# A change to a kernel

A Trainium2 kernel in raw Bass. Each change is traced through the code before it is run; then its result is given, and at the end why.

## The inputs

From the reference program:

~~~python
D_MODEL = 1024
BATCH = 1
SEQ = 512
DEPTH = 1
DEC_BATCH = 8
DEC_SEQ = 4
PAST_LEN = 2048
PAGE_SIZE = 128
N_HEADS = 8
HEAD_DIM = 64
D_ATTN = N_HEADS * HEAD_DIM
MOBA_BLOCK = 256
MOBA_TOPK = 3
Q_BLOCK = 128
N_GROUPS = 8
D_SGU = 512
GROUP_DIM = D_SGU // N_GROUPS
CHUNK = 128
N_BUCKETS = 32
MAX_DISTANCE = 128
EPS = 1e-6
LN_EPS = 1e-5
SPLIT_POINTS = (D_ATTN, 2 * D_ATTN, 3 * D_ATTN, 4 * D_ATTN, 4 * D_ATTN + D_SGU, 4 * D_ATTN + 2 * D_SGU, 4 * D_ATTN + 3 * D_SGU, 4 * D_ATTN + 3 * D_SGU + D_MODEL)
D_IN_PROJ = 4 * D_ATTN + 3 * D_SGU + 2 * D_MODEL
kernel_name = 'hybrid_moba_gmlp_decode_step'
_drawn_inputs = setup_inputs
def setup_inputs(seed: int = 0) -> dict:
    key = jax.random.key(seed)
    ks = jax.random.split(key, 18)
    n_pages = PAST_LEN // PAGE_SIZE
    n_used = DEC_BATCH * n_pages
    n_phys = (5 * n_used) // 4
    nrm = jax.random.normal
    f32 = jnp.float32
    x_prompt = nrm(ks[0], (BATCH, SEQ, D_MODEL), f32)
    x_sample = nrm(ks[1], (DEC_BATCH, DEC_SEQ, D_MODEL), f32)
    cache_k = nrm(ks[2], (DEPTH, n_phys, PAGE_SIZE, N_HEADS, HEAD_DIM), f32)
    cache_v = nrm(ks[3], (DEPTH, n_phys, PAGE_SIZE, N_HEADS, HEAD_DIM), f32)
    page_table = jax.random.permutation(ks[4], n_phys)[:n_used].reshape(DEC_BATCH, n_pages).astype(jnp.int32)
    rel_bias = 0.5 * nrm(ks[5], (N_BUCKETS, N_HEADS), f32)
    norm_g = 1.0 + 0.1 * nrm(ks[6], (DEPTH, D_MODEL), f32)
    w_in = nrm(ks[7], (DEPTH, D_MODEL, D_IN_PROJ), f32) * D_MODEL ** -0.5
    sgu_ln_g = 1.0 + 0.1 * nrm(ks[8], (DEPTH, D_SGU), f32)
    sgu_ln_b = 0.02 * nrm(ks[9], (DEPTH, D_SGU), f32)
    w_s = nrm(ks[10], (DEPTH, N_GROUPS, CHUNK, CHUNK), f32) * CHUNK ** -0.5
    b_s = 1.0 + 0.1 * nrm(ks[11], (DEPTH, N_GROUPS, CHUNK), f32)
    w_pa = nrm(ks[12], (DEPTH, D_ATTN, D_MODEL), f32) * D_ATTN ** -0.5
    w_pb = nrm(ks[13], (DEPTH, D_SGU, D_MODEL), f32) * D_SGU ** -0.5
    w_o = nrm(ks[14], (DEPTH, D_MODEL, D_MODEL), f32) * D_MODEL ** -0.5
    final_norm_g = 1.0 + 0.1 * nrm(ks[15], (D_MODEL,), f32)
    return {'x_prompt': x_prompt, 'x_sample': x_sample, 'cache_k': cache_k, 'cache_v': cache_v,
            'page_table': page_table, 'rel_bias': rel_bias, 'norm_g': norm_g, 'w_in': w_in,
            'sgu_ln_g': sgu_ln_g, 'sgu_ln_b': sgu_ln_b, 'w_s': w_s, 'b_s': b_s,
            'w_pa': w_pa, 'w_pb': w_pb, 'w_o': w_o, 'final_norm_g': final_norm_g}
def setup_inputs(seed=0):
    import zlib
    import numpy as np
    out = dict(_drawn_inputs(seed))
    spreads = {}
    factors = {'cache_k': 3.185, 'cache_v': 2.94, 'sgu_ln_b': 2.893, 'b_s': 2.74}
    for name, (base, spread) in spreads.items():
        noise = np.random.default_rng([zlib.crc32(name.encode()), seed]).standard_normal(out[name].shape)
        drawn = base * np.exp(spread * noise) if base else spread * noise
        out[name] = jnp.asarray(drawn.astype(out[name].dtype))
    for name, factor in factors.items():
        out[name] = (out[name] * factor).astype(out[name].dtype)
    return out
~~~

## The kernel

This version passes the check below. Parts that the changes do not touch are left out, as marked.

~~~python
import math
from contextlib import ExitStack
import numpy as np
import concourse.bass as bass
from concourse import mybir
F32 = mybir.dt.float32
F32R = mybir.dt.float32r
I32 = mybir.dt.int32
ALU = mybir.AluOpType
ACT = mybir.ActivationFunctionType
AX = mybir.AxisListType
P = 128
DM = 1024
SEQ = 512
NB = 8
TD = 4
NSR = NB * TD
ROWS = SEQ + NSR
HALF = ROWS // 2
KC = DM // P
NH = 8
HD = 64
DA = NH * HD
PAIRS = DA // P
PAST = 2048
PG = 128
NPG = PAST // PG
PAGES = NB * NPG
TOPK = 3
NBUCK = 32
MAXD = 128
EPS = 1e-6
LN_EPS = 1e-5
UNIT = 8.0
NEG = -1e30
GELU_C = math.sqrt(2.0 / math.pi)
GELU_S = math.sqrt(0.044715)
VLEN = 384
KR = 4
VR_ = 4
KB = 8
N_QKV = 12
T_GA, T_GMA, T_GV, T_GU, T_GB, T_GMB, T_PB, T_PA, T_WO = 12, 16, 24, 28, 32, 36, 44, 48, 52
COLUMN = (list(range(0, 12)) + list(range(12, 16)) + list(range(28, 36)) + list(range(20, 24))
          + list(range(16, 20)) + list(range(24, 28)) + list(range(36, 44)))
N_TILES = 60
GA, GB, GMA, GU, GV, GMB = 0, 4, 8, 16, 20, 16
PIECES = [(2 * i, 2 * i + 1) for i in range(6)] + [(12,), (13,), (14,), (15,)]
MIXED = [0, 2, 1, 3, 4, 6, 5, 7]
LAG = 24
CLOSE = {27: 130, 28: 134, 29: 135, 30: 136, 31: 137}
STEPS = 144
PLACE = [0 if q % 2 == 0 and q <= 24 or q == 28 else 1 if q <= 9 else 2 if q <= 23 else 3 + (q - 25) % 4 for q in range(32)]
BLOCKS = [(c, ys) for c in range(PAIRS) for ys in ((0, 1), (2,), (3,))]
def block_at(t):
    if t % 16 in (5, 10, 15) and 5 <= t < 16 * PAIRS:
        return 3 * (t // 16) + t % 16 // 5 - 1
    return None
def parts(i):
    ys = BLOCKS[i][1]
    starts = [0, P] if len(ys) == 2 else [0]
    return [(x, y, o, (y + 1) * P) for x, (y, o) in enumerate(zip(ys, starts))], sum(y + 1 for y in ys) * P
def parts_before(i):
    return sum(2 * len(ys) for _, ys in BLOCKS[:i])
def bucket(d):
    d = max(int(d), 0)
    if d < NBUCK // 2:
        return d
    half = NBUCK // 2
    return min(half + int(math.log(d / half) / math.log(MAXD / half) * (NBUCK - half)), NBUCK - 1)
def onehot(dists):
    e = np.zeros((NBUCK, len(dists)), np.float32)
    for n, d in enumerate(dists):
        e[bucket(d), n] += UNIT
        e[NBUCK - 1, n] -= UNIT
    return e
C_ID, C_OVER, C_TOTAL, C_SUM, C_OWN, C_BLK, C_DIAG, C_TRI = 0, 128, 256, 384, 416, 420, 424, 425
C_COLS = 489
I_E15, I_ELOC, I_EVEC, I_VMASK = 0, 512, 640, 1024
I_COLS = 1408
T_TRIL, T_REP, T_DIAG = 0, 128, 160
T_COLS = 192
def constants():
    c = np.zeros((P, C_COLS + NB * 32), np.float32)
    row, col = np.arange(P)[:, None], np.arange(P)[None, :]
    blk = row % 32 // 8
    result = 8 * (row // 32) + row % 8
    c[:, C_ID:C_ID + P] = np.eye(P)
    c[:, C_OVER:C_OVER + P] = result == result.T
    c[:, C_TOTAL:C_TOTAL + P] = result == col % 32
# ... lines 91 to 100 left out
    c[:, C_COLS:] = m.reshape(P, NB * 32)
    i = np.zeros((NBUCK, I_COLS), np.float32)
    for t in range(TD):
        i[:, I_E15 + t * P:I_E15 + (t + 1) * P] = onehot([P + t - j for j in range(P)])
        i[:, I_ELOC + t * 32:I_ELOC + (t + 1) * 32] = onehot([t - j for _ in range(NB) for j in range(TD)])
    i[:, I_EVEC:I_EVEC + VLEN] = onehot([u - P for u in range(VLEN)])
    i[:, I_VMASK:I_VMASK + VLEN] = np.where(np.arange(VLEN) < P, NEG, 0.0)
    s = np.zeros((P, T_COLS), np.float32)
    s[:, T_TRIL:T_TRIL + P] = row <= col
    s[:, T_REP:T_REP + 32] = row == np.arange(32)[None, :] % TD
    s[0:32, T_DIAG:T_DIAG + 32] = np.arange(32)[:, None] // TD == np.arange(32)[None, :] // TD
    return c, i, s
def matmuls_before(n):
    if n <= T_PB:
        return 2 * n
    return 2 * T_PB + 4 * min(n - T_PB, 8) + 2 * max(n - T_WO, 0)
def evictions_before(n):
    return min(n, T_PB) + max(n - T_WO, 0)
def values_step(q):
    return CLOSE.get(q, 4 * q + LAG)
def value_place(q):
    same = [p for p in range(q) if PLACE[p] == PLACE[q]]
    return PLACE[q], len(same) + 1, same[-1] if same else None
def first_of(q):
    return 8 * (q // 2) + q % 2
def load_step(q):
    first = {1: 8, 11: 64, 25: 113, 26: 115, 27: 117}
    return first[q] if q in first else values_step(value_place(q)[2])
def gate_step(b):
    return 16 * b + 18 if b < NB - 1 else 129
def exp_step(b):
    return 16 * b + 20 if b < NB - 1 else 130
def probs_step(b):
    return 16 * b + 22 if b < NB - 1 else 132
def sum_step(b):
    return 16 * b + 24 if b < NB - 1 else 135
def scale_step(b):
    return 16 * b + 37 if b < NB - 2 else 131 if b < NB - 1 else 138
def out_step_of(b):
    return 16 * b + 44 if b < NB - 2 else 132 if b < NB - 1 else 139
def sample_at(t, step):
    for b in range(NB):
        if step(b) == t:
            return b
    return None
LAST = [4, 0, 1, 2, 3]
def mix_tile(n):
    return (n - T_PB) % 4
def unit_of(u):
    n, w = T_PA + u // 4, u % 4
    return (n, w % 2, w // 2) if n == T_WO - 1 else (n, w // 2, w % 2)
def mix_column(t, x):
    return 4 * (t // 2) + 2 * x + t % 2
def build(nc, x_p, x_s, cache_k, cache_v, page_table, rel_bias, norm_g, w_in, ln_g, ln_b, w_s, b_s, w_pa, w_pb,
          w_o, fin_g, cst, ini, sgc, y_p, y_s, k_p, v_p, k_s, v_s, sgu_s):
    with ExitStack() as ctx:
        top = [(nc.sbuf_base + 31) // 32 * 32]
        def at(name, shape, dt, offset):
            return nc.alloc_sbuf_tensor_at(name, shape, dt, offset=offset)
        def sb(name, shape, dt=F32):
            size = 4 * int(np.prod(shape[1:]))
            off = top[0]
            top[0] += (size + 31) // 32 * 32
            return at(name, shape, dt, off)
        def sem(name):
            return ctx.enter_context(nc.semaphore(name))
        x_at = top[0]
        XH = sb("XH", [P, KC, ROWS], F32R)
        XL = sb("XL", [P, KC, ROWS], F32R)
        wraw_at = top[0]
        WRAW = sb("WRAW", [P, 2, KC, 2 * P])
        wh_at = top[0]
        WH = sb("WH", [P, 2, KC, P], F32R)
        wl_at = top[0]
        WL = sb("WL", [P, 2, KC, P], F32R)
        kv_at = top[0]
        KRAW = sb("KRAW", [P, KR, DA])
        KT = sb("KT", [P, KB, DA])
        v_at = top[0]
        VRAW = sb("VRAW", [P, VR_, DA])
        qk_at = top[0]
        QT = sb("QT", [P, PAIRS, ROWS])
        KTS = sb("KTS", [P, PAIRS, ROWS])
        VROW = sb("VROW", [P, 4, DA])
        TPH = sb("TPH", [P, NH, 2 * P])
        APX = sb("APX", [P, 2, SEQ])
        APT = sb("APT", [P, 2, SEQ])
        g_at = top[0]
        G = sb("G", [P, 24, ROWS])
        TG = sb("TG", [P, ROWS])
        CST = sb("CST", [P, C_COLS])
        PTB = sb("PTB", [1, PAGES], I32)
        QR = sb("QR", [P, 16, NSR])
        QW = sb("QW", [P, 16, 32])
        LOCS = sb("LOCS", [P, NB, 32])
        B15 = sb("B15", [P, 32])
        VS = sb("VS", [P, DA])
        SC = sb("SC", [P, 4 * P])
        PT = sb("PT", [P, 4, P])
        SCL = sb("SCL", [P, 32])
        PLT = sb("PLT", [P, 32])
        OTS = sb("OTS", [P, P])
        KP = sb("KP", [P, 8])
        R = sb("R", [P, 40])
        GS = sb("GS", [P, 40])
# ... lines 206 to 208 left out
        BMX = at("BMX", [P, 32], F32, bmx_at)
        RANK = sb("RANK", [P, 8])
        SEL = sb("SEL", [P, 8])
        M1 = sb("M1", [P, 1])
        NEGM = sb("NEGM", [P, 1])
        L2 = sb("L2", [P, 2])
        RL = sb("RL", [P, 1])
        LMX0 = sb("LMX0", [P, NB])
        LMX = sb("LMX", [P, NB])
        SS = sb("SS", [P, 16])
        MS = sb("MS", [P, 16])
        RSTD = sb("RSTD", [P, 8])
        NHALF = sb("NHALF", [P, 1])
        NMX = sb("NMX", [P, 4])
        PLS = sb("PLS", [P, 4])
        assert top[0] <= nc.sbuf_usable_end, (top[0], nc.sbuf_usable_end)
        o = g_at
        XR = at("XR", [P, 5, DM], F32, o); o += 5 * DM * 4
        GBC = at("GBC", [P, DM], F32, o); o += DM * 4
        JUNK = at("JUNK", [P, DM], F32, o); o += DM * 4
        INI = at("INI", [NBUCK, I_COLS], F32, o); o += I_COLS * 4
        TAB = at("TAB", [NBUCK, NH], F32, o); o += NH * 4
        TB = at("TB", [NBUCK, TD, P], F32, o); o += TD * P * 4
        VEC = at("VEC", [NH, VLEN], F32, o); o += VLEN * 4
        GROW = at("GROW", [P, DM // 4], F32, o); o += DM
        ONE = at("ONE", [P, P], F32, o); o += P * 4
        assert o <= g_at + 24 * ROWS * 4
        RS = at("RS", [P, 4, 4, P], F32, g_at + GB * ROWS * 4)
        QC = at("QC", [P, NB, PAIRS, 32], F32, g_at + GV * ROWS * 4)
        LOCM = at("LOCM", [P, NB * 32], F32, g_at + GV * ROWS * 4 + NB * DA)
        BW = at("BW", [P, 4, 32], F32, g_at + GV * ROWS * 4 + NB * DA + NB * 128)
        VT = at("VT", [P, 2, ROWS], F32, g_at + GMA * ROWS * 4)
        RSS = at("RSS", [NSR, 4, P], F32, g_at + (GMA + 2) * ROWS * 4)
        o = qk_at
        YBH = at("YBH", [P, PAIRS, ROWS], F32R, o); o += PAIRS * ROWS * 4
        YBL = at("YBL", [P, PAIRS, ROWS], F32R, o); o += PAIRS * ROWS * 4
        mh_at = o
        VEX = at("VEX", [P, 12, DA], F32, o)
        VN = at("VN", [P, 4, DA], F32, o); o += 4 * DA * 4
        VNS = at("VNS", [NSR, DA], F32, o); o += DA * 4
        WSR = at("WSR", [P, NH, P], F32, o); o += NH * P * 4
        TZ = at("TZ", [P, 2, PAIRS, P], F32, o - NH * P * 4)
        WST = at("WST", [P, NH, P], F32, o); o += NH * P * 4
        WSB = at("WSB", [NSR, NH, NSR], F32, o); o += NH * NSR * 4
        LNG = at("LNG", [P, DA], F32, mh_at - PAIRS * ROWS * 4)
        LNB = at("LNB", [P, DA], F32, mh_at - PAIRS * ROWS * 4 + DA * 4)
        BSB = at("BSB", [P, PAIRS, P], F32, o)
        SGC = at("SGC", [P, T_COLS], F32, o); o += PAIRS * P * 4
        BST = at("BST", [P, 2, 8], F32, o); o += 64
        TG2 = at("TG2", [P, ROWS], F32, o); o += ROWS * 4
        assert o <= g_at, (o, g_at)
        VP = [VRAW[:], at("VGU", [P, 4, DA], F32, g_at + GU * ROWS * 4)[:], at("VQT", [P, 4, DA], F32, qk_at)[:]] + [VEX[:, 4 * x:4 * x + 4] for x in range(3)]
        assert mh_at + 12 * DA * 4 <= g_at
        MH = at("MH", [P, KC, ROWS], F32R, mh_at)
        ML = at("ML", [P, KC, ROWS], F32R, kv_at)
        assert kv_at + 4 * KC * ROWS <= v_at
        FX = [at(f"FX{r}", [P, DM], F32, (x_at + 8704 + 4096 * r) if r < 2 else (x_at + 17408 + 8704 + 4096 * (r - 2)) if r < 4 else v_at)
              for r in range(5)]
        FG = at("FG", [P, DM], F32, v_at + 4096)
        FJ = at("FJ", [P, DM], F32, g_at + GMB * ROWS * 4)
        PS = at("PS", [P, 2, 512], F32, g_at + (GMB + 2) * ROWS * 4)
        WO = [at(f"WO{i}", [P, 4, 512], F32, o) for i, o in enumerate((wraw_at, wraw_at + KC * 2 * P * 4, g_at + GA * ROWS * 4, g_at + GB * ROWS * 4))]
        OH = [at(f"OH{i}", [P, 2, 512], F32R, o) for i, o in enumerate((wh_at, wh_at + 4096, x_at, x_at + 4096))]
        OL = [at(f"OL{i}", [P, 2, 512], F32R, o) for i, o in enumerate((wl_at, wl_at + 4096, x_at + 17408, x_at + 17408 + 4096))]
        BK = [ctx.enter_context(nc.psum_tensor(f"BK{i}", [P, 512], F32)) for i in range(8)]
        SCB, OUT = [BK[4], BK[2]], BK[5]
        MB = [BK[0], BK[1], BK[6], BK[7]]
        OB = [[BK[2], BK[3], BK[4], BK[5]], MB]
        TX = [BK[i] for i in (4, 5, 6, 7, 3, 1, 4, 5, 6, 7)]
        EARLY = [[BK[0], BK[1]], [BK[2], BK[3]]]
        IDN = CST[:, C_ID:C_ID + P]
        OVER, TOTAL = CST[:, C_OVER:C_OVER + P], CST[:, C_TOTAL:C_TOTAL + P]
        TRI = CST[:, C_TRI:C_TRI + 64].rearrange("p (n m) -> p n m", n=8)
        vec_d = nc.dram_tensor("vec_scratch", [NH, VLEN], F32, kind="Internal").ap()
        x_ld = [sem(f"x_ld{r}") for r in range(5)]
        id_ld, cst_ld, ini_ld, pt_ld, g_ld, w0_ld = (sem(n) for n in ("id_ld", "cst_ld", "ini_ld", "pt_ld", "g_ld", "w0_ld"))
        gbc_pe, gbc_ok = sem("gbc_pe"), sem("gbc_ok")
        w_ld = [sem("w_ld0"), sem("w_ld1")]
        k_ld = [sem(f"k_ld{i}") for i in range(KR)]
        v_ld = [sem(f"v_ld{i}") for i in range(6)]
        zero_ok, ss_ok, ms_ok, rstd_ok, xn_ok = sem("zero_ok"), sem("ss_ok"), sem("ms_ok"), sem("rstd_ok"), sem("xn_ok")
        xt_pe, xt_hi, xt_lo = sem("xt_pe"), sem("xt_hi"), sem("xt_lo")
        tb_ok, tab_pe, tab_ok, vec_st, tph_ld = sem("tb_ok"), sem("tab_pe"), sem("tab_ok"), sem("vec_st"), sem("tph_ld")
        w_hi, w_lo, pj = sem("w_hi"), sem("w_lo"), sem("pj")
        pj_ev = [sem("pj_ev0"), sem("pj_ev1")]
        mb_ev = [sem(f"mb_ev{i}") for i in range(4)]
        rows_pe, rs_ev, rs_st, qc_ok = sem("rows_pe"), sem("rs_ev"), sem("rs_st"), sem("qc_ok")
        loc_pe, loc_ok, lmx_pe, lmx_ok = sem("loc_pe"), sem("loc_ok"), sem("lmx_pe"), sem("lmx_ok")
        kt_ok, sc_pe, qr_pe, qr_ok, qw_ok, bw_ok = sem("kt_ok"), sem("sc_pe"), sem("qr_pe"), sem("qr_ok"), sem("qw_ok"), sem("bw_ok")
        r_ok, gm_pe, gm_ev, eb_ok, ex_ok = sem("r_ok"), sem("gm_pe"), sem("gm_ev"), sem("eb_ok"), sem("ex_ok")
        pt_pe, pt_ok, pl_ok, lm_pe, rl_ok = sem("pt_pe"), sem("pt_ok"), sem("pl_ok"), sem("lm_pe"), sem("rl_ok")
        pv_pe, lv_pe, ots_ok, ot_pe, ot_ev = sem("pv_pe"), sem("lv_pe"), sem("ots_ok"), sem("ot_pe"), sem("ot_ev")
        ps_pe, pm_ok, ae_ok, ap_ok, at_pe = sem("ps_pe"), sem("pm_ok"), sem("ae_ok"), sem("ap_ok"), sem("at_pe")
        a0_ok, a1_ok, av_pe, av_ev = sem("a0_ok"), sem("a1_ok"), sem("av_pe"), sem("av_ev")
        tg_ok, ge_act, ge_dve, ug_ok = sem("tg_ok"), sem("ge_act"), sem("ge_dve"), sem("ug_ok")
        sgw_ld, ln_ld, bs_ld = sem("sgw_ld"), sem("ln_ld"), sem("bs_ld")
        wst_pe, wst_ok, wsb_pe, wsb_ok = sem("wst_pe"), sem("wst_ok"), sem("wsb_pe"), sem("wsb_ok")
        vr_pe, vr_ev, var_ok, vrs_ok, vn_ok, sgu_st = (sem(n) for n in ("vr_pe", "vr_ev", "var_ok", "vrs_ok", "vn_ok", "sgu_st"))
        z_pe, z_ev, yb_ok, ybh_ok, ybl_ok = sem("z_pe"), sem("z_ev"), sem("yb_ok"), sem("ybh_ok"), sem("ybl_ok")
        yah_ok, yal_ok = sem("yah_ok"), sem("yal_ok")
        mix_ok, mx_hi, mx_lo = sem("mix_ok"), sem("mx_hi"), sem("mx_lo")
        fx_ld, fg_ld, h_ok, fsa_ok, fma_ok, fss_ok, fms_ok, frs_ok, fg_ok, fya_ok, fy_ok, y_st = (sem(n) for n in (
            "fx_ld", "fg_ld", "h_ok", "fsa_ok", "fma_ok", "fss_ok", "fms_ok", "frs_ok", "fg_ok", "fya_ok", "fy_ok", "y_st"))
        ya_st = sem("ya_st")
        wt_pe, op_pe, so_pe, ps_ok, sr_pe = sem("wt_pe"), sem("op_pe"), sem("so_pe"), sem("ps_ok"), sem("sr_pe")
        wo_ld = [sem(f"wo_ld{i}") for i in range(4)]
        dchain = sem("dchain")
        def wait(eng, s, v):
            if v > 0:
                eng.wait_ge(s, v)
        def w_need(m):
            return sum(32 if T_PB <= 2 * i < T_WO else 16 for i in range(m % 2, m + 1, 2))
        block = ctx.enter_context(nc.Block())
        @block.sync
        def _(sp):
            def load_w(m):
                if m < T_WO // 2 + 2:
                    wait(sp, w_lo, 2 * m - 2)
                slot = m % 2
                if 2 * m >= T_WO:
                    cb, kh = (m - T_WO // 2) // 2, m % 2
                    sp.dma_start(WO[m - T_WO // 2][:], w_o[0, kh * 512:(kh + 1) * 512, cb * 512:(cb + 1) * 512].rearrange("(k p) n -> p k n", p=P)
                                 ).then_inc(wo_ld[m - T_WO // 2], 16)
                elif 2 * m >= T_PB:
                    src = w_pb if 2 * m < T_PA else w_pa
                    for x in range(2):
                        c = m % 2 * 4 * P + x * 2 * P
                        sp.dma_start(WRAW[:, slot, 4 * x:4 * x + 4, :],
                                     src[0, :, c:c + 2 * P].rearrange("(k p) n -> p k n", p=P)).then_inc(w_ld[slot], 16)
                else:
                    c = COLUMN[2 * m] * P
                    sp.dma_start(WRAW[:, slot], w_in[0, :, c:c + 2 * P].rearrange("(k p) n -> p k n", p=P)).then_inc(w_ld[slot], 16)
            def load_x(r):
                sp.dma_start(XR[:, r, :], x_p[0, r * P:(r + 1) * P, :]).then_inc(x_ld[r], 16)
# ... lines 343 to 352 left out
            load_w(1)
            sp.dma_start(INI[:], ini).then_inc(ini_ld, 16)
            sp.dma_start(TAB[:], rel_bias).then_inc(ini_ld, 16)
            sp.dma_start(CST[:, P:], cst[:, P:C_COLS]).then_inc(cst_ld, 16)
            sp.dma_start(LOCM[:], cst[:, C_COLS:]).then_inc(cst_ld, 16)
            sp.dma_start(PTB[:], page_table.rearrange("(a b) n -> a (b n)", a=1)).then_inc(pt_ld, 16)
            k_regs = [sp.alloc_register(f"k_page{j}") for j in range(4)]
            v_regs = [sp.alloc_register(f"v_page{j}") for j in range(4)]
            def load_k(i):
                if i % 4 == 0:
                    sp.load(k_regs, PTB[0:1, first_of(i // 4):first_of(i // 4) + 7:2])
                wait(sp, kt_ok, i - KR + 1)
                page = sp.snap(k_regs[i % 4], min_val=0, max_val=cache_k.shape[1] - 1)
                sp.dma_start(KRAW[:, i % KR, :], cache_k[0, bass.ds(page, 1)].rearrange("a p h d -> (a p) (h d)")).then_inc(k_ld[i % KR], 16)
            def load_v(q):
                place, _, prior = value_place(q)
                sp.load(v_regs, PTB[0:1, first_of(q):first_of(q) + 7:2])
                if prior is not None:
                    sp.wait_ge(pv_pe, prior + 1)
                elif place == 1:
                    sp.wait_ge(tph_ld, 16)
                    sp.wait_ge(lmx_ok, 1)
                elif place == 2:
                    sp.wait_ge(ps_pe, len(BLOCKS))
                elif place == 3:
                    sp.wait_ge(yb_ok, 5)
                    sp.wait_ge(sgu_st, 16)
                for j in range(4):
                    page = sp.snap(v_regs[j], min_val=0, max_val=cache_v.shape[1] - 1)
                    sp.dma_start(VP[place][j:P:4], cache_v[0, bass.ds(page, 1)].rearrange("a (b t) h d -> (a t) b (h d)", b=4)
                                 ).then_inc(v_ld[place], 16)
            for m in range(2, 8):
                load_w(m)
                if m == 3:
                    sp.wait_ge(pt_ld, 16)
                    for i in range(KR):
                        load_k(i)
                if m == 4:
                    load_v(0)
            for t in range(STEPS):
                if t + KR < PAGES:
                    load_k(t + KR)
                if t % 8 == 2:
                    load_w(8 + t // 8)
                for q in range(1, PAGES // 4):
                    if load_step(q) == t:
                        load_v(q)
                if t == 134:
                    sp.wait_ge(pj, matmuls_before(T_PB))
                    for r in range(4):
                        sp.dma_start(FX[r][:], x_p[0, r * P:(r + 1) * P, :]).then_inc(fx_ld, 16)
                if t == 72:
                    sp.wait_ge(av_ev, len(BLOCKS))
                    sp.dma_start(SGC[:], sgc).then_inc(sgw_ld, 16)
                    sp.dma_start(WSR[:], w_s[0].rearrange("g t s -> t g s")).then_inc(sgw_ld, 16)
                    sp.dma_start(LNG[:], bass.AP(ln_g.tensor, ln_g.offset, [[0, P], [1, DA]])).then_inc(ln_ld, 16)
                    sp.dma_start(LNB[:], bass.AP(ln_b.tensor, ln_b.offset, [[0, P], [1, DA]])).then_inc(ln_ld, 16)
                if t == 92:
                    sp.wait_ge(wsb_ok, 1)
                    for e in range(2):
                        sp.dma_start(BSB[e * HD:(e + 1) * HD], bass.AP(b_s.tensor, b_s.offset + e * P, [[0, HD], [2 * P, PAIRS], [1, P]])).then_inc(bs_ld, 16)
            for m in range(26, N_TILES // 2):
                if m == 28:
                    sp.wait_ge(yal_ok, 2)
                load_w(m)
                if m == 26:
                    sp.wait_ge(pv_pe, PAGES // 4)
                    sp.dma_start(FX[4][0:NSR, :], x_s.rearrange("b t d -> (b t) d")).then_inc(fx_ld, 16)
                    sp.dma_start(FG[:], bass.AP(fin_g.tensor, fin_g.offset, [[0, P], [1, DM]])).then_inc(fg_ld, 16)
            sp.wait_ge(fy_ok, 1)
            sp.dma_start(y_s.rearrange("b t d -> (b t) d"), FX[4][0:NSR, :]).then_inc(y_st, 16)
            for r in range(4):
                if r < 3:
                    sp.wait_ge(fya_ok, r + 1)
                    sp.dma_start(y_p[0, r * P:(r + 1) * P, 0:512], FX[r][:, 0:512]).then_inc(y_st, 16)
                sp.wait_ge(fy_ok, r + 2)
                sp.dma_start(y_p[0, r * P:(r + 1) * P, 512:DM], FX[r][:, 512:DM]).then_inc(y_st, 16)
            sp.wait_ge(ya_st, 16)
            sp.wait_ge(y_st, 16 * 8)
            sp.wait_ge(sgu_st, 16)
            sp.wait_ge(rs_st, 16 * 16)
        @block.tensor
        def _(pe):
# ... lines 436 to 467 left out
            def run(g, steps=99):
                for _ in range(steps):
                    if next(g, 0) == 0:
                        break
            def warm(count, bank=0):
                for _ in range(count):
                    mm(BK[bank][:, 0:256], VS[:, 0:P], VS[:, 0:256], start=True, stop=True)
# ... lines 475 to 535 left out
            turn_x(8)
            turn_x(9)
            run(early(0, 1))
            run(early(1, 1))
            for n in range(2, N_QKV):
                first = half(n, 0)
                run(first)
                if n == 3:
                    pe.wait_ge(tb_ok, 1)
                    for t in range(TD):
                        mm(BK[2][:, 0:P], TB[:, t, :], INI[:, I_E15 + t * P:I_E15 + (t + 1) * P], start=(t == 0), stop=(t == 3))
                    for t in range(TD):
                        mm(BK[3][:, 0:32], TB[:, t, :], INI[:, I_ELOC + t * 32:I_ELOC + (t + 1) * 32], start=(t == 0), stop=(t == 3))
                    mm(BK[3][0:NH, 64:64 + VLEN], TAB[:], INI[:, I_EVEC:I_EVEC + VLEN], start=True, stop=True).then_inc(tab_pe, 1)
                if n - 1 >= 4:
                    rows(n - 1)
                if n == 5:
                    for x in range(4):
                        for b in range(4):
                            last = mm(BK[2][32 * b:32 * b + 32, x * P:(x + 1) * P], IDN[:, 32 * x:32 * x + 32], QT[:, :, SEQ:ROWS], start=True, stop=True)
                    last.then_inc(qr_pe, 1)
                if n == 9:
                    pe.wait_ge(qc_ok, 4)
                    pe.wait_ge(tab_ok, 1)
                    for b in range(NB):
                        for c in range(PAIRS):
                            last = mm(BK[3][32 * c:32 * c + 32, b * 32:(b + 1) * 32], QC[:, b, c, :], KTS[:, c, SEQ:ROWS], start=True, stop=True)
                    last.then_inc(loc_pe, 1)
                if n == N_QKV - 1:
                    pe.wait_ge(loc_ok, 1)
                    pe.wait_ge(qr_ok, 1)
                    mm(BK[2][:, 0:NB], OVER, LMX0[:], start=True, stop=True).then_inc(lmx_pe, 1)
                run(half(n, 1))
            pe.wait_ge(lmx_ok, 1)
            def page_scores(q):
                b, x = q // 4, q % 4
                pe.wait_ge(kt_ok, 4 * q + 4)
                if x == 0:
                    pe.wait_ge(qw_ok, b + 1)
                    wait(pe, pt_ok, b - 1)
                for k in range(4):
                    for c in range(PAIRS):
                        f = 4 * c + k
                        last = mm(SCB[b % 2][32 * c:32 * c + 32, x * P:(x + 1) * P], QW[:, f, :], KT[:, 4 * (q % 2):4 * (q % 2) + 4, 32 * f:32 * f + 32],
                                  start=(k == 0), stop=(k == 3))
                last.then_inc(sc_pe, 1)
            def page_values(q):
                b, x = q // 4, q % 4
                place, loads, _ = value_place(q)
                pe.wait_ge(v_ld[place], 64 * loads)
                if x == 0:
                    wait(pe, ots_ok, b)
                    pe.wait_ge(pt_ok, b + 1)
                for p in range(4):
                    for c in range(PAIRS):
                        last = mm(OUT[32 * c:32 * c + 32, 0:P], PT[:, x, 32 * p:32 * p + 32], VP[place][:, p, c * P:(c + 1) * P],
                                  start=(x == 0 and p == 0), stop=False)
                last.then_inc(pv_pe, 1)
                if x == 3:
                    pe.wait_ge(pl_ok, b + 1)
                    for c in range(PAIRS):
                        last = mm(OUT[32 * c:32 * c + 32, 0:P], PLT[:], VS[:, c * P:(c + 1) * P], start=False, stop=True)
                    last.then_inc(lv_pe, 1)
            def gate_sums(b):
                wait(pe, rl_ok, b)
                wait(pe, ot_ev, b - 1)
                pe.wait_ge(r_ok, b + 1)
                mm(BK[3][:, 0:40], OVER, R[:], start=True, stop=True).then_inc(gm_pe, 1)
            def turn_probs(b):
                pe.wait_ge(ex_ok, 2 * b + 1)
                for x in range(4):
                    last = pe.transpose(SCB[b % 2][:, x * P:(x + 1) * P], SC[:, x * P:(x + 1) * P], IDN)
                last.then_inc(pt_pe, 1)
            def prob_sums(b):
                pe.wait_ge(gm_ev, b + 1)
                wait(pe, ot_ev, b - 1 if b < NB - 1 else b)
                pe.wait_ge(ex_ok, 2 * b + 2)
                for x in range(2):
                    last = mm(BK[3][:, 0:1], TOTAL, L2[:, x:x + 1], start=(x == 0), stop=(x == 1))
                last.then_inc(lm_pe, 1)
            def turn_out(b):
                pe.wait_ge(ots_ok, b + 1)
                pe.wait_ge(gm_ev, min(b + 2, NB))
                pe.wait_ge(rl_ok, b + 2 if b < NB - 2 else b + 1)
                pe.transpose(BK[3][:, 0:P], OTS[:], IDN).then_inc(ot_pe, 1)
# ... lines 621 to 633 left out
            def prompt_turn(i):
                pe.wait_ge(ap_ok, parts_before(i + 1))
                for e in range(2):
                    for j in range(parts(i)[1] // P):
                        last = pe.transpose(BK[6 + e][:, j * P:(j + 1) * P], APX[:, e, j * P:(j + 1) * P], IDN)
                last.then_inc(at_pe, 1)
# ... lines 640 to 649 left out
            def turn_mixing():
                pe.wait_ge(sgw_ld, 32)
                for g in range(NH):
                    last = pe.transpose(BK[6 + g // 4][:, g % 4 * P:(g % 4 + 1) * P], WSR[:, g, :], IDN)
                last.then_inc(wst_pe, 1)
            def sample_mixing():
                pe.wait_ge(wst_ok, 1)
                rep = SGC[:, T_REP:T_REP + 32]
                wst = WST[:]
                mm(BK[6][0:32, 0:256], rep, bass.AP(wst.tensor, wst.offset, [list(wst.ap[0]), [P, NH], [0, NB], [1, TD]]),
                   start=True, stop=True).then_inc(wsb_pe, 1)
# ... lines 661 to 700 left out
            for t in range(STEPS):
                run(fill, 2)
                if t == 0:
                    rows(N_QKV - 1)
                if t % 4 == 0 and 4 <= t <= PAGES:
                    page_scores(t // 4 - 1)
                for q in range(PAGES // 4):
                    if t == values_step(q):
                        page_values(q)
# ... lines 710 to 745 left out
            def out_tile(n):
                pe.wait_ge(w_lo, n + 1)
                for kk in range(2):
                    last = out_step(n, kk, range(4))
                if n < T_WO + 3:
                    last.then_inc(wt_pe, 1)
# ... lines 752 to 760 left out
            def out_sums():
                pe.wait_ge(h_ok, 4)
                for cb in range(2):
                    pe.wait_ge(ps_ok, cb + 1)
                    mm(OB[0][2 + cb][0:32, :], CST[:, C_SUM:C_SUM + 32], PS[:, cb, :], start=True, stop=True).then_inc(sr_pe, 1)
# ... lines 766 to 780 left out
        def _(act):
            def copy(o, i):
                return act.activation(o, i, ACT.Copy)
# ... lines 784 to 802 left out
            def squares(r):
                n = P if r < 4 else NSR
                act.wait_ge(x_ld[r], 16)
                wait(act, ss_ok, r)
                act.activation(JUNK[0:n], XR[0:n, r, :], ACT.Square, accum_out=SS[0:n, r:r + 1]).then_inc(ss_ok, 1)
            def x_hi(r):
                n = P if r < 4 else NSR
                for kk in range(2):
                    u = 2 * r + kk
                    act.wait_ge(xt_pe, u + 1)
                    copy(XH[:, 4 * kk:4 * kk + 4, r * P:r * P + n], TX[u][:, 0:4 * n].rearrange("p (k n) -> p k n", k=4)).then_inc(xt_hi, 1)
# ... lines 814 to 867 left out
            def gelu_square(g):
                n = T_GV + g
                src = G[:, (GV if g < 4 else GU) + g % 4]
                act.wait_ge(pj_ev[0], n + 1)
                act.wait_ge(pj_ev[1], n + 1)
                wait(act, ge_dve, 2 * g)
                act.activation(TG[:], src, ACT.Square, scale=GELU_S).then_inc(ge_act, 1)
            def gelu_tanh(g):
                act.wait_ge(ge_dve, 2 * g + 1)
                act.activation(TG[:], TG[:], ACT.Tanh, scale=GELU_C).then_inc(ge_act, 1)
            def exponentials(b):
                act.wait_ge(eb_ok, b + 1)
                wait(act, lm_pe, b)
                wait(act, pl_ok, b)
                act.activation(SC[:], SC[:], ACT.Exp, bias=NEGM[:], scale=1.0 / UNIT, accum_out=L2[:, 0:1]).then_inc(ex_ok, 1)
                act.activation(SCL[:], LOCS[:, b, :], ACT.Exp, bias=NEGM[:], scale=1.0 / UNIT, accum_out=L2[:, 1:2]).then_inc(ex_ok, 1)
            def probs_out(b):
                act.wait_ge(pt_pe, b + 1)
                wait(act, lv_pe, b)
                for x in range(4):
                    last = copy(PT[:, x, :].rearrange("p (b g m) -> p g b m", b=4, g=4), SCB[b % 2][:, x * P:(x + 1) * P].rearrange("p (g b m) -> p g b m", g=4, b=4))
                last.then_inc(pt_ok, 1)
            def scale_out(b):
                act.wait_ge(rl_ok, b + 1)
                act.wait_ge(lv_pe, b + 1)
                wait(act, ot_pe, b)
                act.activation(OTS[:], OUT[:, 0:P], ACT.Copy, scale=RL[:, 0:1]).then_inc(ots_ok, 1)
# ... lines 895 to 901 left out
            def prompt_out(i):
                n = parts(i)[1]
                act.wait_ge(at_pe, i + 1)
                wait(act, av_pe, i)
                for e in range(2):
                    copy(APT[:, e, 0:n], BK[6 + e][:, 0:n]).then_inc(a0_ok, 1)
            def mix_high(m):
                n, x, h = unit_of(PIECES[m][0])
                j = mix_column(mix_tile(n), x)
                cols = slice(h * HALF, (h + len(PIECES[m])) * HALF)
                act.wait_ge(mix_ok, m + 1)
                if m == 0:
                    act.wait_ge(pv_pe, PAGES // 4)
                copy(MH[:, j, cols], G[:, GMA + j, cols]).then_inc(mx_hi, 1)
            for t in range(STEPS):
# ... lines 917 to 957 left out
            def squares_of(r, cb, made, done, count):
                n = P if r < 4 else NSR
                act.wait_ge(h_ok, made)
                wait(act, done, count)
                half = slice(512 * cb, 512 * cb + 512)
                act.activation(FJ[0:n, half], FX[r][0:n, half], ACT.Square, accum_out=SS[0:n, 8 * cb + r:8 * cb + r + 1]).then_inc(done, 1)
            def scale_first(r):
                act.wait_ge(fg_ok, r + 1)
                act.wait_ge(frs_ok, r + 2)
                act.activation(FX[r][:, 0:512], FX[r][:, 0:512], ACT.Copy, scale=RSTD[:, r:r + 1]).then_inc(fya_ok, 1)
# ... lines 968 to 985 left out
        def _(dve):
            chain = [0]
            def link(ins):
                ins.then_inc(dchain, 1)
                chain[0] += 1
                dve.wait_ge(dchain, chain[0])
            def f32(t):
                return t.bitcast(F32)
# ... lines 994 to 1011 left out
            def mean_square(r):
                n = P if r < 4 else NSR
                dve.wait_ge(ss_ok, r + 1)
                dve.tensor_scalar(MS[0:n, r:r + 1], SS[0:n, r:r + 1], 1.0 / DM, EPS, ALU.mult, ALU.add).then_inc(ms_ok, 1)
# ... lines 1016 to 1053 left out
            def rows_out(n):
                i = n - 4
                bp, bs = BK[4 + 2 * (i % 2)], BK[5 + 2 * (i % 2)]
                dve.wait_ge(rows_pe, i + 1)
                if n < 8:
                    dve.tensor_copy(RS[:, n % 4], bp[:].rearrange("p (r n) -> p r n", r=4))
                    dve.tensor_copy(RSS[:, n % 4], bs[0:NSR, 0:P]).then_inc(rs_ev, 1)
                else:
                    vc = slice((n - 8) * P, (n - 7) * P)
                    dve.tensor_copy(VROW[:, :, vc], bp[:].rearrange("p (r n) -> p r n", r=4))
                    dve.tensor_copy(VS[:, vc], bs[:, 0:P]).then_inc(rs_ev, 1)
            for n in range(N_QKV):
# ... lines 1066 to 1086 left out
                if n == 1:
# ... lines 1088 to 1095 left out
                    dve.tensor_tensor(LOCS[:], bass.AP(src.tensor, src.offset, [list(src.ap[0]), [0, NB], [1, 32]]),
                                      LOCM[:].rearrange("p (b n) -> p b n", b=NB), ALU.add)
                    dve.tensor_tensor(VEC[:], BK[3][0:NH, 64:64 + VLEN], INI[0:NH, I_VMASK:I_VMASK + VLEN], ALU.add).then_inc(tab_ok, 1)
            def page_turn(i):
                dve.wait_ge(k_ld[i % KR], 16 * (i // KR + 1))
                wait(dve, sc_pe, (i - KB) // 4 + 1)
                dve.transpose(KT[:, i % KB, :], KRAW[:, i % KR, :]).then_inc(kt_ok, 1)
            def local_turn(b):
                dve.wait_ge(ex_ok, 2 * b + 2)
                wait(dve, lv_pe, b)
                dve.transpose(PLT[:], SCL[:]).then_inc(pl_ok, 1)
            def silu(n, h):
                k = n - T_GA if n < T_GMA else 4 + n - T_GB
                if n == T_GB and h == 0:
                    dve.wait_ge(rs_st, 16 * 16)
                dve.wait_ge(tg_ok, 2 * k + h + 1)
                cols = slice(h * HALF, (h + 1) * HALF)
                g = (GA + n - T_GA) if n < T_GMA else (GB + n - T_GB)
                dve.scalar_tensor_tensor(out=G[:, g, cols], in0=(TG if n < T_GMA else TG2)[:, cols], scalar=1.0, in1=BK[h][:, 0:HALF], op0=ALU.add,
                                         op1=ALU.mult).then_inc(pj_ev[h], 1)
            def gelu_inner(g):
                src = G[:, (GV if g < 4 else GU) + g % 4]
                dve.wait_ge(ge_act, 2 * g + 1)
                dve.scalar_tensor_tensor(out=TG[:], in0=TG[:], scalar=1.0, in1=src, op0=ALU.add, op1=ALU.mult).then_inc(ge_dve, 1)
            def gelu_outer(g):
                src = G[:, (GV if g < 4 else GU) + g % 4]
                dve.wait_ge(ge_act, 2 * g + 2)
                dve.scalar_tensor_tensor(out=src, in0=TG[:], scalar=1.0, in1=src, op0=ALU.add, op1=ALU.mult).then_inc(ge_dve, 1)
            def page_sums(q):
                b, x = q // 4, q % 4 // 2
                dve.wait_ge(sc_pe, q + 1)
                if x == 0:
                    wait(dve, r_ok, b)
                sc = SCB[b % 2][:, 2 * x * P:(2 * x + 2) * P].rearrange("p (s n k) -> p n s k", s=2, n=4)
                summed = dve.tensor_reduce(R[:, 4 * x:4 * x + 4], sc, AX.XY, ALU.add)
                if x == 1:
                    link(summed)
                    last_page = SCB[b % 2][:, 4 * P - 32:4 * P]
                    link(dve.tensor_tensor(last_page, last_page, B15[:], ALU.add))
                peak = dve.tensor_reduce(KP[:, 4 * x:4 * x + 4], sc, AX.XY, ALU.max)
                if x == 1:
                    link(peak)
                    blk, kp = CST[:, C_BLK:C_BLK + 4], KP[:]
                    dve.tensor_tensor(R[:, 8:40].rearrange("p (n j) -> p n j", n=8), bass.AP(blk.tensor, blk.offset, [list(blk.ap[0]), [0, 8], [1, 4]]),
                                      bass.AP(kp.tensor, kp.offset, [list(kp.ap[0]), [1, 8], [0, 4]]), ALU.mult).then_inc(r_ok, 1)
            def choose(b):
                dve.wait_ge(gm_pe, b + 1)
                dve.tensor_copy(GS[:], BK[3][:, 0:40]).then_inc(gm_ev, 1)
                dve.wait_ge(gm_ev, b + 1)
                ga, sel = GS[:, 0:8], SEL[:]
                by_m = bass.AP(ga.tensor, ga.offset, [list(ga.ap[0]), [0, 8], [1, 8]])
                by_n = bass.AP(ga.tensor, ga.offset, [list(ga.ap[0]), [1, 8], [0, 8]])
                dve.tensor_tensor(CM1[:], by_m, by_n, ALU.is_gt)
                link(dve.tensor_tensor(CM2[:], by_m, by_n, ALU.is_equal))
                link(dve.tensor_tensor(CM2[:], CM2[:], TRI, ALU.mult))
                link(dve.tensor_tensor(CM1[:], CM1[:], CM2[:], ALU.add))
                link(dve.tensor_reduce(RANK[:], CM1[:], AX.X, ALU.add))
                link(dve.tensor_scalar(SEL[:], RANK[:], TOPK - 0.5, NEG, ALU.is_ge, ALU.mult))
                link(dve.tensor_tensor(BMX[:].rearrange("p (n j) -> p n j", n=8), GS[:, 8:40].rearrange("p (n j) -> p n j", n=8),
                                       bass.AP(sel.tensor, sel.offset, [list(sel.ap[0]), [1, 8], [0, 4]]), ALU.add))
                link(dve.tensor_reduce(M1[:], BMX[:], AX.X, ALU.max))
                dve.tensor_scalar(NEGM[:], M1[:], LMX[:, b:b + 1], -1.0 / UNIT, ALU.max, ALU.mult)
                wait(dve, pt_pe, b)
                for x in range(2):
                    cols, four = slice(2 * x * P, (2 * x + 2) * P), SEL[:, 4 * x:4 * x + 4]
                    last = dve.tensor_tensor(SC[:, cols].rearrange("p (s k n) -> p s n k", s=2, n=4), SCB[b % 2][:, cols].rearrange("p (s n k) -> p s n k", s=2, n=4),
                                             bass.AP(four.tensor, four.offset, [list(four.ap[0]), [0, 2], [1, 4], [0, 32]]), ALU.add)
                last.then_inc(eb_ok, 1)
            def sums_out(b):
                dve.wait_ge(lm_pe, b + 1)
                wait(dve, ots_ok, b)
                dve.reciprocal(RL[:], BK[3][:, 0:1]).then_inc(rl_ok, 1)
            def sample_out(b):
                dve.wait_ge(ot_pe, b + 1)
                for e in range(2):
                    rr = slice(e * HD, (e + 1) * HD)
                    s, g = BK[3][rr, 4 * e:4 * e + 4], G[rr, GA:GA + 4, SEQ + TD * b:SEQ + TD * b + TD]
                    last = dve.tensor_tensor(g, bass.AP(s.tensor, s.offset, [list(s.ap[0]), [40, PAIRS], [1, TD]]), g, ALU.mult)
                last.then_inc(ot_ev, 1)
            def prompt_max(i):
                c = BLOCKS[i][0]
# ... lines 1177 to 1214 left out
            def mask_sample_mixing():
                dve.wait_ge(wsb_pe, 1)
                dg = SGC[0:32, T_DIAG:T_DIAG + 32]
                dve.tensor_tensor(WSB[:], BK[6][0:32, 0:256].rearrange("p (g n) -> p g n", g=NH),
                                  bass.AP(dg.tensor, dg.offset, [list(dg.ap[0]), [0, NH], [1, 32]]), ALU.mult).then_inc(wsb_ok, 1)
# ... lines 1220 to 1230 left out
            def norm_scale(r):
                n = P if r < 4 else NSR
                dst = VN[:, r, :] if r < 4 else VNS[:]
                dve.wait_ge(vrs_ok, r + 1)
                dve.wait_ge(vr_ev, r + 1)
                dve.scalar_tensor_tensor(out=dst, in0=dst, scalar=RSTD[0:n, r:r + 1], in1=LNB[0:n], op0=ALU.mult, op1=ALU.add).then_inc(vn_ok, 1)
# ... lines 1237 to 1243 left out
                    tz, gb = TZ[:, r % 2], G[:, GB:GB + 4, r * P:(r + 1) * P]
                    dve.tensor_tensor(tz, bk[:].rearrange("p (c n) -> p c n", c=PAIRS), BSB[:], ALU.add).then_inc(z_ev, 1)
                else:
                    tz, gb = TZ[:, 0, :, 0:32], G[:, GB:GB + 4, SEQ:ROWS]
                    bsv = BSB[:, :, 0:TD]
                    dve.tensor_tensor(tz.rearrange("p c (b t) -> p c b t", t=TD), bk[:, 0:128].rearrange("p (c b t) -> p c b t", c=PAIRS, t=TD),
                                      bass.AP(bsv.tensor, bsv.offset, [list(bsv.ap[0]), [P, PAIRS], [0, NB], [1, TD]]), ALU.add).then_inc(z_ev, 1)
                dve.wait_ge(z_ev, r + 1)
                dve.scalar_tensor_tensor(out=gb, in0=tz, scalar=0.5, in1=gb, op0=ALU.mult, op1=ALU.mult).then_inc(yb_ok, 1)
            def mixed_b(e):
                n, x, h = T_PB + e // 4, e % 4 // 2, e % 2
                dve.wait_ge(pj, matmuls_before(T_PB) + e + 1)
                g = G[:, GMB + mix_column(mix_tile(n), x), h * HALF:(h + 1) * HALF]
                dve.scalar_tensor_tensor(out=g, in0=g, scalar=1.0, in1=MB[e % 4][:, 0:HALF], op0=ALU.add, op1=ALU.mult).then_inc(mb_ev[e % 4], 1)
            def mixed_a(m):
                for e in PIECES[m]:
                    n, x, h = unit_of(e)
                    j = mix_column(mix_tile(n), x)
                    dve.wait_ge(pj, matmuls_before(T_PA) + e + 1)
                    if e == 0:
                        for bank in range(4):
                            dve.wait_ge(mb_ev[bank], 4)
                    g = G[:, GMA + j, h * HALF:(h + 1) * HALF]
                    dve.scalar_tensor_tensor(out=g, in0=g, scalar=1.0, in1=MB[e % 4][:, 0:HALF], op0=ALU.add, op1=ALU.mult).then_inc(mb_ev[e % 4], 1)
                for e in PIECES[m]:
                    dve.wait_ge(mb_ev[e % 4], 4 + e // 4 + 1)
                n, x, h = unit_of(PIECES[m][0])
                cols = slice(h * HALF, (h + len(PIECES[m])) * HALF)
                g = G[:, GMA + j, cols]
                dve.tensor_tensor(g, g, G[:, GMB + j, cols], ALU.add).then_inc(mix_ok, 1)
            def mix_low(m):
                n, x, h = unit_of(PIECES[m][0])
                j = mix_column(mix_tile(n), x)
                cols = slice(h * HALF, (h + len(PIECES[m])) * HALF)
                dve.wait_ge(mx_hi, m + 1)
                dve.tensor_tensor(ML[:, j, cols], G[:, GMA + j, cols], f32(MH[:, j, cols]), ALU.subtract).then_inc(mx_lo, 1)
            for t in range(STEPS):
                n = N_QKV + t // 4
                if t == 0:
                    rows_out(N_QKV - 1)
                if t < PAGES:
                    page_turn(t)
                if t % 4 == 0 and 4 <= t <= 128:
                    if T_GA <= n - 1 < T_GMA or T_GB <= n - 1 < T_GMB:
                        silu(n - 1, 1)
                if t % 8 == 1 and 9 <= t < PAGES:
                    page_sums(t // 4 - 1)
                if t == PAGES:
                    page_sums(PAGES // 4 - 1)
                if block_at(t - 5) is not None:
                    prompt_gate(block_at(t - 5))
                if t % 4 == 2 and t < 128 and (T_GA <= n < T_GMA or T_GB <= n < T_GMB):
                    silu(n, 0)
                if block_at(t - 2) is not None:
                    prompt_norm(block_at(t - 2))
                if sample_at(t, gate_step) is not None:
                    choose(sample_at(t, gate_step))
                if sample_at(t, probs_step) is not None:
                    local_turn(sample_at(t, probs_step))
                if sample_at(t - 1, sum_step) is not None:
                    sums_out(sample_at(t - 1, sum_step))
                if t % 4 == 0 and t > 128:
                    split_lo(T_PB + 2 + (t - 132) // 4)
                if sample_at(t - 1, out_step_of) is not None:
                    sample_out(sample_at(t - 1, out_step_of))
                if t == 142:
                    dve.wait_ge(yah_ok, PAIRS + 1)
                    dve.tensor_tensor(XL[:, 0:4, SEQ:ROWS], G[:, GA:GA + 4, SEQ:ROWS], f32(XH[:, 0:4, SEQ:ROWS]), ALU.subtract).then_inc(yal_ok, 1)
                if block_at(t) is not None:
                    prompt_max(block_at(t))
                if t % 4 == 2 and 54 <= t < 86:
                    gelu_inner((t - 54) // 4)
                if t % 4 == 3 and 55 <= t < 87:
                    gelu_outer((t - 55) // 4)
                if t == 88:
                    mask_mixing()
                if t == 89:
                    mask_sample_mixing()
                if t in (91, 93, 95, 97, 99):
                    norm_rows((t - 91) // 2)
                if t in (94, 96, 98, 100, 102):
                    norm_scale((t - 94) // 2)
# ... lines 1326 to 1352 left out
            def first_square(r):
                n = P if r < 4 else NSR
                dve.wait_ge(fsa_ok, r + 1)
                dve.tensor_scalar(MS[0:n, 8 + r:9 + r], SS[0:n, r:r + 1], 1.0 / DM, EPS, ALU.mult, ALU.add).then_inc(fma_ok, 1)
            def first_weights(r):
                dve.tensor_tensor(FX[r][:, 0:512], FX[r][:, 0:512], FG[:, 0:512], ALU.mult).then_inc(fg_ok, 1)
# ... lines 1359 to 1365 left out
            def final_scale(i):
                r = LAST[i]
                n, cols = (P, slice(512, DM)) if r < 4 else (NSR, slice(0, DM))
                dve.wait_ge(frs_ok, i + 1)
                dve.scalar_tensor_tensor(out=FX[r][0:n, cols], in0=FX[r][0:n, cols], scalar=RSTD[0:n, r:r + 1], in1=FG[0:n, cols], op0=ALU.mult,
                                         op1=ALU.mult).then_inc(fy_ok, 1)
# ... lines 1372 to 1399 left out
            def f32(t):
                return t.bitcast(F32)
            def inverse_root(r, ready, done):
                n = P if r < 4 else NSR
                pool.wait_ge(ready, r + 1)
                wait(pool, done, r)
                pool.tensor_tensor(RSTD[0:n, r:r + 1], MS[0:n, r:r + 1], NHALF[0:n], ALU.pow).then_inc(done, 1)
# ... lines 1407 to 1423 left out
            def split_lo(n):
                pool.wait_ge(w_hi, n + 1)
                if n == N_QKV + 2:
                    pool.wait_ge(w_lo, n)
                pool.tensor_tensor(WL[:, n % 2], WRAW[:, n // 2 % 2, :, n % 2 * P:(n % 2 + 1) * P], f32(WH[:, n % 2]), ALU.subtract).then_inc(w_lo, 1)
            def gate_product(c):
                pool.wait_ge(pj_ev[0], T_GB + c + 1)
                pool.wait_ge(pj_ev[1], T_GB + c + 1)
                pool.wait_ge(ge_dve, 2 * (4 + c) + 2)
                pool.tensor_tensor(G[:, GB + c], G[:, GB + c], G[:, GU + c], ALU.mult).then_inc(ug_ok, 1)
# ... lines 1434 to 1465 left out
_INS = ["x_prompt", "x_sample", "cache_k", "cache_v", "page_table", "rel_bias", "norm_g", "w_in", "sgu_ln_g", "sgu_ln_b",
        "w_s", "b_s", "w_pa", "w_pb", "w_o", "final_norm_g"]
_OUTS = [(1, SEQ, DM), (NB, TD, DM), (1, 1, SEQ, NH, HD), (1, 1, SEQ, NH, HD), (1, NB, TD, NH, HD), (1, NB, TD, NH, HD), (1, NB, TD, DA)]
def kernel(**inputs):
# ... lines 1470 to 1475 left out
    for name, a in named:
        arrays[f"in_{name}"] = a
        args.append(nc.dram_tensor(f"in_{name}", a.shape, mybir.dt.from_np(a.dtype), kind="ExternalInput").ap())
    for i, shape in enumerate(_OUTS):
        args.append(nc.dram_tensor(f"out_{i}", shape, F32, kind="ExternalOutput").ap())
# ... lines 1481 to 1484 left out
~~~

## The check

Each version is built for the chip and then run in the instruction-level simulator with its race detector on. The run must end, and the outputs must be finite and agree with the reference within bounds. A version can fail by a data race, a semaphore race, a deadlock, NaN or inf, wrong values, a read of memory that it has not written, or a refusal by the build. The simulator fills memory that was never written with NaN and refuses most reads of bytes that still belong to an earlier tile.

## Change 1, to the kernel above

~~~diff
--- before.py
+++ after.py
@@ -47,6 +47,7 @@
 GA, GB, GMA, GU, GV, GMB = 0, 4, 8, 16, 20, 16
 PIECES = [(2 * i, 2 * i + 1) for i in range(6)] + [(12,), (13,), (14,), (15,)]
 MIXED = [0, 2, 1, 3, 4, 6, 5, 7]
+AHEAD = 3
 LAG = 24
 CLOSE = {27: 130, 28: 134, 29: 135, 30: 136, 31: 137}
 STEPS = 144
@@ -138,6 +139,8 @@
     return 16 * b + 37 if b < NB - 2 else 131 if b < NB - 1 else 138
 def out_step_of(b):
     return 16 * b + 44 if b < NB - 2 else 132 if b < NB - 1 else 139
+def turned_at(t):
+    return [i for i in ((2 * t, 2 * t + 1) if t < AHEAD else (t + AHEAD,)) if i < PAGES]
 def sample_at(t, step):
     for b in range(NB):
         if step(b) == t:
@@ -295,7 +298,7 @@
         rows_pe, rs_ev, rs_st, qc_ok = sem("rows_pe"), sem("rs_ev"), sem("rs_st"), sem("qc_ok")
         loc_pe, loc_ok, lmx_pe, lmx_ok = sem("loc_pe"), sem("loc_ok"), sem("lmx_pe"), sem("lmx_ok")
         kt_ok, sc_pe, qr_pe, qr_ok, qw_ok, bw_ok = sem("kt_ok"), sem("sc_pe"), sem("qr_pe"), sem("qr_ok"), sem("qw_ok"), sem("bw_ok")
-        r_ok, gm_pe, gm_ev, eb_ok, ex_ok = sem("r_ok"), sem("gm_pe"), sem("gm_ev"), sem("eb_ok"), sem("ex_ok")
+        rh_ok, r_ok, gm_pe, gm_ev, eb_ok, ex_ok = sem("rh_ok"), sem("r_ok"), sem("gm_pe"), sem("gm_ev"), sem("eb_ok"), sem("ex_ok")
         pt_pe, pt_ok, pl_ok, lm_pe, rl_ok = sem("pt_pe"), sem("pt_ok"), sem("pl_ok"), sem("lm_pe"), sem("rl_ok")
         pv_pe, lv_pe, ots_ok, ot_pe, ot_ev = sem("pv_pe"), sem("lv_pe"), sem("ots_ok"), sem("ot_pe"), sem("ot_ev")
         ps_pe, pm_ok, ae_ok, ap_ok, at_pe = sem("ps_pe"), sem("pm_ok"), sem("ae_ok"), sem("ap_ok"), sem("at_pe")
@@ -390,8 +393,9 @@
                 if m == 4:
                     load_v(0)
             for t in range(STEPS):
-                if t + KR < PAGES:
-                    load_k(t + KR)
+                for i in turned_at(t):
+                    if i + KR < PAGES:
+                        load_k(i + KR)
                 if t % 8 == 2:
                     load_w(8 + t // 8)
                 for q in range(1, PAGES // 4):
@@ -573,6 +577,8 @@
                 if x == 0:
                     pe.wait_ge(qw_ok, b + 1)
                     wait(pe, pt_ok, b - 1)
+                if x == 2:
+                    pe.wait_ge(rh_ok, b + 1)
                 for k in range(4):
                     for c in range(PAIRS):
                         f = 4 * c + k
@@ -1133,7 +1139,9 @@
                     last_page = SCB[b % 2][:, 4 * P - 32:4 * P]
                     link(dve.tensor_tensor(last_page, last_page, B15[:], ALU.add))
                 peak = dve.tensor_reduce(KP[:, 4 * x:4 * x + 4], sc, AX.XY, ALU.max)
-                if x == 1:
+                if x == 0:
+                    peak.then_inc(rh_ok, 1)
+                else:
                     link(peak)
                     blk, kp = CST[:, C_BLK:C_BLK + 4], KP[:]
                     dve.tensor_tensor(R[:, 8:40].rearrange("p (n j) -> p n j", n=8), bass.AP(blk.tensor, blk.offset, [list(blk.ap[0]), [0, 8], [1, 4]]),
@@ -1281,8 +1289,8 @@
                 n = N_QKV + t // 4
                 if t == 0:
                     rows_out(N_QKV - 1)
-                if t < PAGES:
-                    page_turn(t)
+                for i in turned_at(t):
+                    page_turn(i)
                 if t % 4 == 0 and 4 <= t <= 128:
                     if T_GA <= n - 1 < T_GMA or T_GB <= n - 1 < T_GMB:
                         silu(n - 1, 1)
~~~

### Trace

1. The hunks, in order.
- `AHEAD = 3`: a new Python constant.
- `turned_at(t)`: the list of pages that one step turns.
- Semaphore `rh_ok` is declared.
- Sync queue: `load_k(t + KR)` becomes `load_k(i + KR)` over `turned_at(t)`. It touches KRAW, `k_ld`, `kt_ok`, `k_regs`.
- PE `page_scores`: for `x == 2`, `pe.wait_ge(rh_ok, b + 1)`. It concerns SCB, which is BK[4] and BK[2].
- DVE `page_sums`: the `x == 0` peak reduction increments `rh_ok`; `x == 1` keeps its tail.
- DVE loop: `page_turn(t)` becomes `page_turn(i)` over `turned_at(t)`. It touches KT and KRAW.

2. The index lists. t=0 gives 0,1; t=1 gives 2,3; t=2 gives 4,5; t=3 gives 6; t=60 gives 63; t=124 gives 127; t=125 to 143 are empty by `i < PAGES`. Every page 0 to 127 appears once, ascending. The sync queue preloads 0 to 3 and then issues 4,5 / 6,7 / 8,9 / 10 and so on to 127 at t=120 (i=123). `load_k` still sees i in order, so `if i % 4 == 0` refills `k_regs` before the four uses. Coverage closes.

3. KRAW ring. `load_k(i)` waits `kt_ok >= i - 3`, the turn of page i-4, the previous holder of slot i%4. `page_turn(i)` waits `k_ld[i % KR] >= 16 * (i // KR + 1)`; page 6 waits k_ld[2] >= 32. Could two loads on one semaphore overlap? The second waits on `kt_ok`, and that turn itself waited for the earlier load's full 16. It closes, which also meets the Trainium skill's rule of one semaphore per in-flight slot.

4. KT ring, eight slots. `wait(dve, sc_pe, (i - KB) // 4 + 1)`: page 8, now at DVE step 5, waits `sc_pe >= 1`; page 12 at step 9 waits 2; page 127 at step 124 waits 30. Page 8 overwrites slot 0, read by `page_scores(0)`, which raises `sc_pe` to 1. No slot is reused early.

5. Can the earlier waits form a cycle? DVE step 4k+5 now needs `page_scores(k)`, at PE step 4k+4; it used to be step 4k+8. In PE step 4k+4 only `run(fill, 2)` precedes `page_scores`. Visible bank releases are `silu(n,0)` at DVE step 4j+2 and `silu(n-1,1)` at step 4j, all earlier than 4k+5. Other printed PE waits: `gate_sums(b)` at 16b+18 needs `r_ok` from DVE 16b+17; `turn_out(0)` at 44 needs `gm_ev` 2 from DVE 34 and `rl_ok` 2 from DVE 41; `page_values(3)` at 36 needs `pl_ok` 1 from DVE 22. Each lies before the DVE turn that would need that PE step.

6. The new wait in the same light. `page_scores(2)` at PE step 12 needs `rh_ok >= 1`, from `page_sums(1)` at DVE step 9. That call waits `sc_pe >= 2`, PE step 8, and DVE step 9's own turn (page 12) also waits `sc_pe >= 2`. DVE step 13 turns page 16 and waits `sc_pe >= 3`, hence `page_scores(2)`, hence DVE step 9, already passed. For b=7: `page_scores(30)` at PE 124 needs `rh_ok` 8 from DVE 121. No cycle.

7. Sync against DVE: step t of the sync queue waits for the turn of page t+3 at DVE step t, and that turn needs a load issued at sync step t-4. The relative distance between the two queues is as it was, so `load_w` and `load_v` waits are not placed further ahead of a K load that DVE needs.

8. What did `kt_ok` order by accident? `page_sums(4b+1)` at DVE 16b+9 reads columns 0:256 of SCB[b%2]; `page_scores(4b+2)` writes columns 256:384 of the same bank. The Trainium skill's PSUM page says that even disjoint columns of one bank collide between engines. Previously `kt_ok >= 16b+12` came from a turn at DVE 16b+11, after the reads. Now page 16b+11 is turned at 16b+8, before them. Is the lost order restored? `rh_ok` rides on `peak`, the last of the two reads; `summed` precedes it on the strict FIFO VectorE queue. Attached to the engine instruction, it fires on completion, so the order is restored for `page_scores(4b+2)` and, by PE order, `page_scores(4b+3)`.

9. The second half: `page_sums(4b+3)` at 16b+17 reads and adds B15 into the same bank. The next score write there is `page_scores(4(b+2))`, behind `wait(pe, pt_ok, b - 1)`, which is `pt_ok >= b+1` in the earlier b. `turn_probs(b)` writes it behind `ex_ok` 2b+1, which follows `eb_ok`, which follows `choose(b)`. Neither leans on `kt_ok`. R and KP: `page_sums(4b+5)` at DVE 16b+25 overwrites R after `choose(b)` waited `gm_pe` at 16b+18. Closed.

10. Does x=0 still deliver its values to x=1? R[:,0:4] and KP[:,0:4] are written at 16b+9. At 16b+17 the reader of KP comes after several `link` waits. `rh_ok` has one producer, DVE, and one increment per b, so `b + 1` can be met only by its own increment.

11. Other DVE accesses that now fall after the satisfying turn (steps 4q+1 to 4q+3). `rows_out(11)` reads BK[6], BK[7] at step 0, still before pages 0 to 3 are turned. `sums_out` and `sample_out` on BK[3] are covered by `rl_ok` and `ot_ev`. `choose` reads BK[3] and raises `gm_ev`, awaited by `prob_sums`. `prompt_gate(0)` falls at DVE 10, later than any turn that gated nearby PE steps even before, so it could not have relied on `kt_ok`. `mask_sample_mixing` at 89 similarly precedes `norm_rows` at 91, whose PE input had, through `kt_ok`, only DVE 87 behind it.

12. `turn_gated`, `spatial`, `query_rows` and `half` are left out, so their explicit waits are not visible; the presence of `vr_ev`, `z_ev`, `pj_ev` and `qw_ok` shows semaphores for those handoffs. Nothing printed shows an access there losing its order.

13. Late end: page 127 is turned at 124, and `page_scores(31)` at PE 128 waits `kt_ok >= 128`. ML, over KRAW and KT, is written after `mx_hi`, whose first producer waits `pv_pe >= 32`. The PE reads of KT precede those value matmuls. No new operand, tile or byte of SBUF is added; one semaphore is.

14. Weighing. The riskiest new access is the score write of page group 4b+2 into the bank that DVE is still reducing, and `pe.wait_ge(rh_ok, b + 1)` with `peak.then_inc(rh_ok, 1)` closes it. The remaining risk is an implicit order inside the omitted helpers. The forecast is a pass.

Verdict before the run: it passes the check (chance of passing: 80 in 100).

### Result

The version passed the check. It also gave the right result on a Trainium2 chip.

## Why change 1 passed

A near version failed with a data race:

~~~text
PsumBankConflict: PSUM bank conflict (core 0): PE WRITE(BK4) and the earlier DVE READ(BK4) both use PSUM bank 4, partitions 0-31, and nothing orders them: the earlier instruction is DVE instruction #392 and engine PE is only synchronized with DVE instructions through #389.
Prior Instruction I-8583 : DVE TensorReduce out=[dt.float32@KP_77_set:[[8, 128], [1, 4]]] in=[dt.float32@BK4_set:[[512, 128], [32, 4], [128, 2], [1, 32]]] op=AluOpType.max axis=AxisListType.XY 
[cut]
~~~

From that version to this one:

~~~diff
--- before.py
+++ after.py
@@ -299,5 +299,5 @@
         loc_pe, loc_ok, lmx_pe, lmx_ok = sem("loc_pe"), sem("loc_ok"), sem("lmx_pe"), sem("lmx_ok")
         kt_ok, sc_pe, qr_pe, qr_ok, qw_ok, bw_ok = sem("kt_ok"), sem("sc_pe"), sem("qr_pe"), sem("qr_ok"), sem("qw_ok"), sem("bw_ok")
-        r_ok, gm_pe, gm_ev, eb_ok, ex_ok = sem("r_ok"), sem("gm_pe"), sem("gm_ev"), sem("eb_ok"), sem("ex_ok")
+        rh_ok, r_ok, gm_pe, gm_ev, eb_ok, ex_ok = sem("rh_ok"), sem("r_ok"), sem("gm_pe"), sem("gm_ev"), sem("eb_ok"), sem("ex_ok")
         pt_pe, pt_ok, pl_ok, lm_pe, rl_ok = sem("pt_pe"), sem("pt_ok"), sem("pl_ok"), sem("lm_pe"), sem("rl_ok")
         pv_pe, lv_pe, ots_ok, ot_pe, ot_ev = sem("pv_pe"), sem("lv_pe"), sem("ots_ok"), sem("ot_pe"), sem("ot_ev")
@@ -578,4 +578,6 @@
                     pe.wait_ge(qw_ok, b + 1)
                     wait(pe, pt_ok, b - 1)
+                if x == 2:
+                    pe.wait_ge(rh_ok, b + 1)
                 for k in range(4):
                     for c in range(PAIRS):
@@ -1138,5 +1140,7 @@
                     link(dve.tensor_tensor(last_page, last_page, B15[:], ALU.add))
                 peak = dve.tensor_reduce(KP[:, 4 * x:4 * x + 4], sc, AX.XY, ALU.max)
-                if x == 1:
+                if x == 0:
+                    peak.then_inc(rh_ok, 1)
+                else:
                     link(peak)
                     blk, kp = CST[:, C_BLK:C_BLK + 4], KP[:]
~~~

The change turns page 16b+11 at DVE step 16b+8 instead of 16b+11. `page_sums(4b+1)`, at step 16b+9, reads columns 0:256 of `SCB[b % 2]`, and `page_scores(4b+2)` then writes columns 256:384 of that bank. Before the change, `pe.wait_ge(kt_ok, 4 * q + 4)` covered those reads by accident, because the turn it waited for came after them on the DVE queue. Now that turn comes first and proves nothing about the reads.

The protecting pair is `peak.then_inc(rh_ok, 1)` and `pe.wait_ge(rh_ok, b + 1)` under `if x == 2`. `peak` is the last of the two reads, so its increment covers both.

The near version lacks the pair. Its message names a DVE max reduction into `KP`, reading BK4 as instruction #392, while PE is synchronized only through #389. The message does not print the PE instruction; it is likely a third-page score write, since second-half reads are separated from later writes through `eb_ok`, `ex_ok` and `pt_ok`.

The deciding rule, from the message and the Trainium skill's PSUM page, is that two engines must be ordered per bank and quadrant, disjoint columns included. No chip run of the near version is shown.

The trace in hindsight. The forecast was right; step 8 decided it, and the near version's message confirms the lost order.

Step 11 is false twice. "steps 4q+1 to 4q+3": for q >= 1 the newly exposed accesses run from the rest of step 4q to 4q+2, since the old turn opened step 4q+3. "could not have relied on `kt_ok`": `prompt_gate(0)` at DVE 10 preceded the old turn of page 11 at DVE 11, which gated `page_scores(2)` at PE 12; that turn is now at DVE 8.

"at 16b+17" in steps 9 and 10 fails for b=7: `page_sums(31)` runs at 128. Step 5's `r_ok` time and "at 16b+18" fail there too: 128 and 129.

Step 7's "sync step t-4" and its unchanged distance fail at DVE steps 2 to 5, where the load was issued only two or three sync steps earlier: page 6, turned at step 3, is loaded at sync step 1. This is harmless, because the first K load behind `load_w(8)` is still one that DVE step 7 turns.

Step 12 rested on left-out lines and semaphore names; step 5's call sites of `gate_sums` and `turn_out` are unprinted as well. The pass settles both for the simulator.

To carry over. When work that signals a semaphore is moved earlier on its queue, list the reads that used to precede that signal and check that the other engine's next write to the same PSUM bank and quadrant still waits for them, even at disjoint columns.
